# A change to a kernel

A Trainium2 kernel in Tile for eight cores. Each change is traced through the code before it is run; then its result is given, and at the end why.

## The inputs

From the reference program:

~~~python
D_MODEL = 1024
BATCH = 1
SEQ = 512
DEPTH = 2
HEAD_DIM = 64
A_GROUPS = ((128, 1), (512, 4), (2048, 16))
A_HEADS_PER_GROUP = 4
A_HEADS = A_HEADS_PER_GROUP * len(A_GROUPS)
A_WIDTH = A_HEADS * HEAD_DIM
B_HEADS = D_MODEL // HEAD_DIM
B_WIDTH = B_HEADS * HEAD_DIM
N_A = DEPTH // 2
N_B = DEPTH - N_A
D_FF = 2816
CONV_W = 3
ROPE_DIM = HEAD_DIM // 4
ROPE_THETA = 500000.0
BLK = 128
EPS = 1e-6
NEG = -1e30
kernel_name = "yoco_dilated_fox_convffn_trunk"
_drawn_inputs = setup_float32
def setup_float32(seed: int = 0) -> dict:
    key = jax.random.key(0)
    ks = jax.random.split(key, 14)
    def nrm(k, shape, fan_in):
        return jax.random.normal(k, shape, jnp.float32) * fan_in ** -0.5
    return {
        "x": jax.random.normal(ks[0], (BATCH, SEQ, D_MODEL), jnp.float32),
        "norm_gains": 1.0 + 0.05 * jax.random.normal(ks[1], (DEPTH, 4, D_MODEL), jnp.float32),
        "w_qkv_a": nrm(ks[2], (N_A, D_MODEL, 3 * A_WIDTH), D_MODEL),
        "w_o_a": nrm(ks[3], (N_A, A_WIDTH, D_MODEL), A_WIDTH),
        "w_q_b": nrm(ks[4], (N_B, D_MODEL, B_WIDTH), D_MODEL),
        "w_o_b": nrm(ks[5], (N_B, B_WIDTH, D_MODEL), B_WIDTH),
        "kv_norm": 1.0 + 0.05 * jax.random.normal(ks[6], (D_MODEL,), jnp.float32),
        "w_kvf": nrm(ks[7], (D_MODEL, 2 * B_WIDTH + B_HEADS), D_MODEL),
        "b_f": 3.0 + 0.5 * jax.random.normal(ks[8], (B_HEADS,), jnp.float32),
        "w_up": nrm(ks[9], (DEPTH, D_MODEL, 2 * D_FF), D_MODEL),
        "conv_w": nrm(ks[10], (DEPTH, CONV_W, 2 * D_FF), CONV_W),
        "conv_b": 0.01 * jax.random.normal(ks[11], (DEPTH, 2 * D_FF), jnp.float32),
        "w_down": nrm(ks[12], (DEPTH, D_FF, D_MODEL), D_FF),
    }
def setup_float32(seed=0):
    import zlib
    import numpy as np
    out = dict(_drawn_inputs(seed))
    spreads = {}
    factors = {'conv_b': 4.734}
    for name, (base, spread) in spreads.items():
        noise = np.random.default_rng([zlib.crc32(name.encode()), seed]).standard_normal(out[name].shape)
        drawn = base * np.exp(spread * noise) if base else spread * noise
        out[name] = __import__('jax').numpy.asarray(drawn.astype(out[name].dtype))
    for name, factor in factors.items():
        out[name] = (out[name] * factor).astype(out[name].dtype)
    return out
def setup_inputs():
    return {k: jnp.asarray(v).astype(jnp.bfloat16) for k, v in setup_float32(0).items()}
~~~

## The kernel

This version passes the check below. Lines that stand in the diff are not repeated here, as marked.

~~~python
import numpy as np
import ml_dtypes
from concourse import bass, mybir
BF = mybir.dt.bfloat16
F32 = mybir.dt.float32
ACT = mybir.ActivationFunctionType
ALU = mybir.AluOpType
AX = mybir.AxisListType
P = 128
T = 512
D = 1024
KC = 8
TOK = 64
FF = 352
EPS = 1e-6
NEG = -1e30
GROUPS = [list(range(8))]
SUBS = ((0, 128), (128, 128), (256, 96))
def input_shard_spec():
    return {}
def _tables():
    u = np.arange(P)
    residues = {0: [0, 2, 1, 3], 1: [1, 3, 0, 2]}
    masks = np.zeros((2, P, 2, 768), np.float32)
    rope = np.zeros((2, P, 4, 2, 16), np.float32)
    inv = 500000.0 ** (-np.arange(0, 16, 2, dtype=np.float32) / 16)
    for par in range(2):
        res = residues[par]
        for e in range(2):
            tq = 4 * u[:, None] + res[e]
            for b in range(4):
                tk = 4 * u[None, :] + res[b]
                ok = (tq - tk >= 0) & (tq - tk <= 128)
                masks[par, :, e, b * P:(b + 1) * P] = np.where(ok, 0.0, NEG)
            tk = 4 * u[None, :] + res[e]
            causal = tq >= tk
            masks[par, :, e, 512:640] = np.where(causal, 0.0, NEG)
            same = (tq % 16) == (tk % 16)
            masks[par, :, e, 640:768] = np.where(causal & same, 0.0, NEG)
        for b in range(4):
            ang = (4 * u + res[b]).astype(np.float32)[:, None] * inv[None, :]
            c, s = np.cos(ang), np.sin(ang)
            rope[par, :, b, 0] = np.concatenate([c, c], -1)
            rope[par, :, b, 1] = np.concatenate([-s, s], -1)
    consts = np.zeros((P, 128 + 512 + 128), np.float32)
    sel = np.zeros((8, 64, 256), np.float32)
    for c in range(8):
        for hd in range(2):
            sel[c, [2 * c + hd, 32 + 2 * c + hd], hd * 128:(hd + 1) * 128] = -8.0
    consts[:, 0:128] = np.eye(P)
    consts[:, 128:256] = np.triu(np.ones((P, P)))
    consts[:, 256:640] = 1.0
    consts[:, 640:768] = np.where(u[None, :] > u[:, None], NEG, 0.0)
    bf = ml_dtypes.bfloat16
    return masks.reshape(2, P, 1536).astype(bf), rope.reshape(2, P, 128), consts.astype(bf), sel.astype(bf)
def kernel(tc, ins, outs):
    nc = tc.nc
    out = outs[0]
    masks_np, rope_np, consts_np, sel_np = _tables()
    sel_d = nc.inline_tensor(sel_np, name="sel_tab")
    masks_d = nc.inline_tensor(masks_np, name="masks_tab")
    rope_d = nc.inline_tensor(rope_np, name="rope_tab")
    consts_d = nc.inline_tensor(consts_np, name="consts_tab")
    pid = nc.sync.partition_id()
    par = pid % 2
    j = pid // 2
    from contextlib import ExitStack
    with ExitStack() as st:
        wp = st.enter_context(tc.sbuf_pool(name="wp", bufs=1))
        ps = st.enter_context(tc.psum_pool(name="ps", bufs=1))
        def psum(name, dtype=F32, banks=1):
            n = (512 if dtype == F32 else 1024) * banks
            return ps.tile([P, n], dtype, tag=f"ps{banks}", name=name, bufs=4 if banks == 1 else 2)
        def after(ins, fn):
            with tc.issue_after(ins.ins):
                return fn()
        EXPSET, GELUSET = "natural_log_exp_and_others", "gelu_apprx_tanh_and_others"
        nc.scalar.preload_act_table_set(EXPSET)
        def sb(shape, dtype, name):
            return wp.tile(shape, dtype, name=name)
        x = ins["x"][0]
        xv = x.rearrange("(u e p) d -> u e p d", e=2, p=2)
        cst = sb([P, 768], BF, "cst")
        nc.scalar.dma_start(out=cst[:], in_=consts_d[:, :])
        ident = cst[:, 0:128]
        utri = cst[:, 128:640]
        cmask = cst[:, 640:768]
        gains_in = sb([72, 128], BF, "gains_in")
# ... lines 89 to 95 stand in the diff
            pp = par if i < 2 else 1 - par
            nc.sync.dma_start(out=xt_in[i][:], in_=xv[:, i % 2, bass.ds(pp, 1), :].rearrange("u o d -> u (o d)"))
        load_x(0)
        load_x(1)
        rope = sb([P, 4, 2, 16], F32, "rope")
        load_x(2)
        load_x(3)
        for k in range(KC):
            nc.sync.dma_start(out=wqkv[:, k], in_=wq_src[:, k, :, bass.ds(j, 1), :].rearrange("p q o f -> p q (o f)"))
        nc.sync.dma_start(out=rope[:].rearrange("p a b c -> p (a b c)"), in_=rope_d[bass.ds(par, 1)].rearrange("o p f -> p (o f)"))
        mask0 = sb([P, 2, 768], BF, "mask0")
        nc.sync.dma_start(out=mask0[:].rearrange("p a b -> p (a b)"), in_=masks_d[bass.ds(par, 1)].rearrange("o p f -> p (o f)"))
        xown = sb([TOK, D], BF, "xown")
        nc.sync.dma_start(out=xown[:], in_=x[bass.ds(pid * TOK, TOK), :])
        woAB = wp.tile([P, 8, D], BF, tag="big", bufs=2, name="woAB")
        woA, woB = woAB[:, 0:4], woAB[:, 4:8]
        woa = ins["w_o_a"][0].rearrange("(g j f) d -> g f j d", g=3, j=4)
        nc.gpsimd.memset(woB[64:128], 0.0)
        nc.sync.dma_start(out=woA[0:64], in_=woa[0])
        nc.sync.dma_start(out=woA[64:128], in_=woa[1])
        nc.sync.dma_start(out=woB[0:64], in_=woa[2])
        cw_in = sb([16, FF], BF, "cw_in")
        nc.sync.dma_start(out=cw_in[0:12], in_=ins["conv_w"].rearrange("l j (h f) -> (l j h) f", h=2)[:, bass.ds(pid * FF, FF)])
        nc.sync.dma_start(out=cw_in[12:16], in_=ins["conv_b"].rearrange("l (h f) -> (l h) f", h=2)[:, bass.ds(pid * FF, FF)])
        dep_on = [None]
        def late_dma(**kw):
            d = nc.sync.dma_start(**kw)
            if dep_on[0] is not None:
                tc.add_manual_dep(d.ins, dep_on[0].ins.name, mybir.DependencyInfo(mybir.DependencyClass.Sync, mybir.DependencyReason.DATA), reason="defer")
            return d
        wup, wdn = [], []
        def load_ffn(l):
            w = sb([P, KC, 2, FF], BF, f"wup{l}")
            src = ins["w_up"][l].rearrange("(c p) (g f) -> p c g f", p=P, g=2)
            for k in range(0, KC, 4):
                for g in range(2):
                    late_dma(out=w[:, k:k + 4, g], in_=src[:, k:k + 4, g, bass.ds(pid * FF, FF)])
            d = sb([P, 3, D], BF, f"wdn{l}")
            for s, (o, n) in enumerate(SUBS):
                late_dma(out=d[0:n, s], in_=ins["w_down"][l][bass.ds(pid * FF + o, n), :])
            wup.append(w)
            wdn.append(d)
        load_ffn(0)
        wk = sb([P, KC, P], BF, "wk")
        wv = sb([P, KC, P], BF, "wv")
        wf = sb([P, KC, 16], BF, "wf")
        sel = sb([64, 256], BF, "sel")
        wq = sb([P, KC, P], BF, "wq")
        wob = wp.tile([P, 8, D], BF, tag="big", bufs=2, name="wob")
        def load_layer1():
            late_dma(out=sel[:], in_=sel_d[bass.ds(pid, 1)].rearrange("o p f -> p (o f)"))
            kvf = ins["w_kvf"].rearrange("(c p) f -> p c f", p=P)
            late_dma(out=wv[:], in_=kvf[:, :, bass.ds(pid * P + D, P)])
            late_dma(out=wf[:], in_=kvf[:, :, 2 * D:2 * D + 16])
            late_dma(out=wk[:], in_=kvf[:, :, bass.ds(pid * P, P)])
            late_dma(out=wq[:], in_=ins["w_q_b"][0].rearrange("(c p) f -> p c f", p=P)[:, :, bass.ds(pid * P, P)])
            late_dma(out=bfb[:], in_=ins["b_f"].rearrange("(o f) -> o f", o=1).to_broadcast([P, 16]))
            late_dma(out=wob[:], in_=ins["w_o_b"][0].rearrange("(c p) f -> p c f", p=P))
            load_ffn(1)
        onesD = sb([P, P], BF, "onesD")
        nc.vector.memset(onesD[:], 1.0 / D)
        pg = psum("pg", BF)
        nc.tensor.transpose(pg[:, 0:72], gains_in[:], ident[0:72, 0:72])
        gt = sb([P, 72], F32, "gt")
        nc.vector.tensor_copy(gt[:], pg[:, 0:72])
        def gain(l, n, k):
            i = (l * 4 + n) * 8 + k
            return gt[:, i:i + 1]
        def gain_row(l, n):
            i = (l * 4 + n) * 8
# ... lines 166 to 177 stand in the diff
            nc.scalar.activation(rstd0[:, i:i + 1], rstd0[:, i:i + 1], ACT.Exp, scale=-0.5)
            pt = psum("pt", BF)
            for k in range(KC):
                nc.tensor.transpose(pt[:, k * P:(k + 1) * P], xt_in[i][:, k * P:(k + 1) * P], ident)
            nc.vector.tensor_copy(xT[:, 0:4, i, :], pt[:, 0:512].rearrange("p (k t) -> p k t", k=4))
            nc.scalar.copy(xT[:, 4:8, i, :], pt[:, 512:1024].rearrange("p (k t) -> p k t", k=4))
        qk = [sb([P, 6, 64], BF, f"qk{i}") for i in range(2)] + [sb([P, 1, 64], BF, f"qk{i}") for i in (2, 3)]
        v = [sb([P, 3, 64], BF, f"v{i}") for i in range(2)] + [sb([P, 1, 64], BF, f"v{i}") for i in (2, 3)]
        QZ = sb([P, 2, 256], BF, "QZ")
        nc.gpsimd.memset(QZ[:], 0.0)
        Q2 = sb([64, 256], BF, "Q2")
        K2 = sb([64, 256], BF, "K2")
        KA = sb([P, 256], BF, "KA")
        KO = sb([P, 256], BF, "KO")
        nc.gpsimd.memset(KO[64:128], 0.0)
        def rope_apply(i, n, koff):
            r = qk[i][:, koff:koff + n, 0:16]
            t1 = sb([P, n, 16], F32, f"t1_{i}")
            t2 = sb([P, n, 16], F32, f"t2_{i}")
            c = rope[:, i, 0, :].unsqueeze(1).to_broadcast([P, n, 16])
            s0 = rope[:, i, 1, 0:8].unsqueeze(1).to_broadcast([P, n, 8])
            s1 = rope[:, i, 1, 8:16].unsqueeze(1).to_broadcast([P, n, 8])
            nc.vector.tensor_tensor(t1[:], r, c, ALU.mult)
# ... lines 201 to 213 stand in the diff
                pt = psum("ptq", BF)
                nc.tensor.transpose(pt[:, 0:128], qk[i][:, 0:2, :].rearrange("p a b -> p (a b)"), ident)
                nc.tensor.transpose(pt[:, 128:256], qk[i][:, 3:5, :].rearrange("p a b -> p (a b)"), ident)
                nc.tensor.transpose(pt[0:64, 256:384], qk[i][:, 2, :], ident)
                nc.tensor.transpose(pt[0:64, 384:512], qk[i][:, 5, :], ident)
                cs = slice(i * P, (i + 1) * P)
                nc.vector.tensor_copy(QZ[0:64, 0, cs], pt[0:64, 0:128])
                nc.scalar.copy(QZ[64:128, 1, cs], pt[64:128, 0:128])
                nc.vector.tensor_copy(KA[:, cs], pt[:, 128:256])
# ... lines 223 to 230 stand in the diff
                pt = psum("ptq", BF)
                nc.tensor.transpose(pt[0:64, 0:128], qk[i][:, 0, :], ident)
                nc.vector.tensor_copy(KO[0:64, (i - 2) * P:(i - 1) * P], pt[0:64, 0:128])
        def softmax_probs(S, heads, width, tagn, ncol):
            nm = wp.tile([P, 2], F32, tag="nm", bufs=4, name=f"nm{tagn}")
            S3 = S.rearrange("p (h w) -> p h w", h=heads)
            nc.vector.reduce_max(nm[:, 0:heads], S3[:, :, 0:width], axis=AX.X)
            nc.vector.tensor_scalar(nm[:, 0:heads], nm[:, 0:heads], -0.125, None, ALU.mult)
            pe = wp.tile([P, 1024], BF, tag="pe", bufs=3, name=f"pe{tagn}")
            pe3 = pe[:, 0:heads * ncol].rearrange("p (h w) -> p h w", h=heads)
            L = wp.tile([P, 2], F32, tag="L", bufs=4, name=f"L{tagn}")
            last = None
            dgs = []
            for hd in range(heads):
                last = nc.scalar.activation(pe3[:, hd, 0:width], S3[:, hd, 0:width], ACT.Exp, bias=nm[:, hd:hd + 1],
                                            scale=0.125, accum_out=L[:, hd:hd + 1])
                nc.vector.reciprocal(L[:, hd:hd + 1], L[:, hd:hd + 1])
                dg = wp.tile([P, P], BF, tag="dg", bufs=6, name=f"dg{tagn}{hd}")
                nc.vector.tensor_scalar(dg[:], ident, L[:, hd:hd + 1], None, ALU.mult)
                dgs.append(dg)
            return pe3, dgs
        def transpose_probs(dst, pe2, dg, blocks, tagn, eng):
            pT = psum(f"pT{tagn}")
            for n, b in enumerate(blocks):
                nc.tensor.matmul(pT[:, n * P:(n + 1) * P], pe2[:, b * P:(b + 1) * P], dg[:], start=True, stop=True)
            nb = len(blocks)
            src = pT[:, 0:nb * P].rearrange("p (b q) -> p b q", b=nb)
            if eng == 0:
# ... lines 259 to 265 stand in the diff
            cs = slice(e * P, (e + 1) * P)
            nc.tensor.matmul(S[:, 0:512], ident, mask0[:, e, 0:512], start=True, stop=False)
            nc.tensor.matmul(S[:, 512:768], ident, mask0[:, e, 512:768], start=True, stop=False)
            nc.tensor.matmul(S[:, 0:256], QZ[:, 0, cs], KA[:], start=False, stop=False)
            nc.tensor.matmul(S[:, 256:512], QZ[:, 0, cs], KO[:], start=False, stop=True)
            nc.tensor.matmul(S[:, 512:640], QZ[:, 1, cs], KA[:, cs], start=False, stop=False)
            nc.tensor.matmul(S[:, 640:768], Q2[:, cs], K2[:, cs], start=False, stop=True)
            Ss.append(S)
        PR = [softmax_probs(Ss[e][:], 1, 768, f"a{e}", 1024) for e in range(2)]
        for e in range(2):
            pe3, dgs = PR[e]
            transpose_probs(PT0[:, e, 0:3], pe3[:, 0], dgs[0], (0, 1, 2), f"a{e}", 0)
            transpose_probs(PT0[:, e, 3:6], pe3[:, 0], dgs[0], (3, 4, 5), f"b{e}", 1)
        O = psum("O", banks=2)
        for b in range(4):
            nc.tensor.matmul(O[0:64, 0:256], v[b][:, 0, :], PT0[:, :, b, :], start=(b == 0), stop=(b == 3))
        for e in range(2):
            nc.tensor.matmul(O[64:128, e * P:(e + 1) * P], v[e][:, 1, :], PT0[:, e, 4, :], start=True, stop=True, skip_group_check=True)
        for e in range(2):
            nc.tensor.matmul(O[0:64, 512 + e * P:512 + (e + 1) * P], v[e][:, 2, :], PT0[:, e, 5, :], start=True, stop=True, skip_group_check=True)
        SA = sb([P, 8, 2, 32], BF, "SA")
        RA = sb([P, 8, 2, 32], BF, "RA")
        nc.gpsimd.memset(SA[64:128, :, 1], 0.0)
        for e in range(2):
            nc.vector.tensor_copy(SA[:, :, 0, e * 16:(e + 1) * 16], O[:, e * P:(e + 1) * P].rearrange("p (s u) -> p s u", s=8))
            nc.scalar.copy(SA[0:64, :, 1, e * 16:(e + 1) * 16], O[0:64, 512 + e * P:512 + (e + 1) * P].rearrange("p (s u) -> p s u", s=8))
        def a2a(dst, src, pattern, **k):
            with tc.collective(replica_groups=GROUPS, shared_outs=[dst], sems=1) as cc:
                inc = cc.remote_dma_broadcast_einops(dst, src, remote_sem=cc.sems[0], **{k.get("kind", "rearrange"): pattern})
                cc.wait_inc(cc.sems[0], inc, acquire=[dst])
        a2a(RA[:].rearrange("p r a b -> p r (a b)"), SA[:].rearrange("p r a b -> p r (a b)"), "R p S f -> S p R f")
        h = sb([P, KC, TOK], F32, "h")
        px = psum("px", BF)
        for k in range(KC):
            nc.tensor.transpose(px[:, k * TOK:(k + 1) * TOK], xown[:, k * P:(k + 1) * P], ident[0:TOK, 0:TOK])
        nc.vector.tensor_copy(h[:].rearrange("p k t -> p (k t)"), px[:, 0:512])
        pcw = psum("pcw", BF)
        cwt = sb([P, 3, 16], F32, "cwt")
        for s, (o, n) in enumerate(SUBS):
            nc.tensor.transpose(pcw[0:n, s * 16:(s + 1) * 16], cw_in[:, o:o + n], ident[0:16, 0:16])
            nc.vector.tensor_copy(cwt[0:n, s, :], pcw[0:n, s * 16:(s + 1) * 16])
        mix = psum("mix")
        for m in range(KC):
            for jj in range(4):
                for a, w in ((0, woA), (1, woB)):
                    rhs = RA[:, 2 * jj:2 * jj + 2, a, :].rearrange("p r (e u) -> p u e r", e=2)
# ... lines 312 to 375 stand in the diff
                up(order[1], range(0, 4))
                first_up[0] = up(order[0], range(4, 8))
                up(order[1], range(4, 8))
                for key in order[2:]:
# ... lines 380 to 436 stand in the diff
        fl = sb([TOK, 16], F32, "fl")
        fa = sb([TOK, 16], F32, "fa")
        nc.vector.tensor_tensor(fl[:], pf[0:TOK, 0:16], bfb[0:TOK], ALU.add)
        nc.vector.scalar_tensor_tensor(fa[:], fl[:], -1.0, fl[:], ALU.mult, ALU.max)
        nc.scalar.activation(fa[:], fa[:], ACT.Exp, scale=-1.0)
        nc.scalar.activation(fa[:], fa[:], ACT.Ln, bias=1.0)
        nc.vector.scalar_tensor_tensor(fl[:], fl[:], 0.0, fa[:], ALU.min, ALU.subtract)
        lf = sb([TOK, 2, 16], BF, "lf")
        nc.vector.tensor_copy(lf[:, 0], fl[:])
        nc.vector.tensor_tensor(lf[:, 1], fl[:], lf[:, 0], ALU.subtract)
        pc = psum("pc")
        for hl in range(2):
            nc.tensor.matmul(pc[0:16, 0:TOK], lf[:, hl, :], utri[0:TOK, 0:TOK], start=(hl == 0), stop=(hl == 1))
        cl = sb([16, TOK], F32, "cl")
        nc.vector.tensor_copy(cl[:], pc[0:16, 0:TOK])
        CL = sb([16, 8, TOK], F32, "CL")
        a2a(CL[:], cl[:], "R p f -> S p R f", kind="repeat")
        off = sb([16, 9], F32, "off")
        zero8 = sb([16, 8], F32, "zero8")
        nc.vector.memset(zero8[:], 0.0)
        nc.vector.memset(off[:, 0:1], 0.0)
        nc.vector.tensor_tensor_scan(off[:, 1:9], CL[:, :, TOK - 1], zero8[:], 0.0, ALU.add, ALU.add)
        nc.vector.tensor_tensor(CL[:], CL[:], off[:, 0:8].unsqueeze(2).to_broadcast([16, 8, TOK]), ALU.add)
        crow = sb([64, T], BF, "crow")
        nc.gpsimd.memset(crow[:], 0.0)
        clf = CL[:].rearrange("p r t -> p (r t)")
        nc.vector.tensor_copy(crow[0:16], clf)
        nc.vector.tensor_tensor(crow[32:48], clf, crow[0:16], ALU.subtract)
        V1 = sb([P, 4, P], BF, "V1")
        VT = sb([P, T], BF, "VT")
# ... lines 467 to 489 stand in the diff
        def scores(i):
            W = (i + 1) * P
# ... lines 492 to 498 stand in the diff
        def values(i, pr):
            pe3, dgs = pr
            PT = wp.tile([P, 2, 4, P], BF, tag="PT", bufs=2, name=f"PT{i}")
            for hd in range(2):
                transpose_probs(PT[:, hd, 0:i + 1], pe3[:, hd], dgs[hd], range(i + 1), f"c{i}{hd}", hd)
            for hd in range(2):
                for b in range(i + 1):
                    nc.tensor.matmul(o1[hd * 64:(hd + 1) * 64, i * P:(i + 1) * P], V1[:, b, hd * 64:(hd + 1) * 64], PT[:, hd, b, :],
                                     start=(b == 0), stop=(b == i), skip_group_check=True)
            nc.vector.tensor_copy(SB[:, 2 * i:2 * i + 2, :], o1[:, i * P:(i + 1) * P].rearrange("p (s t) -> p s t", s=2))
        pr3 = scores(3)
        pr2 = scores(2)
        values(3, pr3)
        pr1 = scores(1)
        values(2, pr2)
        pr0 = scores(0)
        values(1, pr1)
        values(0, pr0)
        a2a(RB[:], SB[:], "R p S f -> S p R f")
        mix = psum("mix1")
# ... lines 519 to 535 stand in the diff
~~~

## The check

Each version is built for the chip and then run in the instruction-level simulator with its race detector on. The run must end, and the outputs must be finite and agree with the reference within bounds. A version can fail by a data race, a semaphore race, a deadlock, NaN or inf, wrong values, a read of memory that it has not written, or a refusal by the build. The simulator fills memory that was never written with NaN and refuses most reads of bytes that still belong to an earlier tile. Tile gives a tile its slot at its first write; tiles of one tag take their slots in the order in which the code first writes them, while other ready work may be reordered; a deadlock over slots is found when the kernel is built. The race detector takes semaphore waits and drains, with what follows from them, as order. Queue order serves between TensorE's matmuls and transposes, except in the row-tile case below; on another engine it does not order a compute instruction's write after an earlier compute instruction's read, whatever the distance. It also counts as data races, when nothing orders them, two engines on one PSUM bank and 32-partition quadrant, reads included; two matmuls from different row tiles of one tiling mode into one bank and quadrant; and two Pool instructions in which different Q7 cores both read or both write the same 16 partitions, the cores being counted from each operand's start partition. A wait on an engine's compute instruction covers its earlier compute instructions. Most reads of SBUF or PSUM bytes last written under another tensor's name are refused, padding included.

## Change 1, to the kernel above

~~~diff
--- before.py
+++ after.py
@@ -89,7 +89,7 @@
         nc.scalar.dma_start(out=gains_in[0:64], in_=ins["norm_gains"].rearrange("l n (c p) -> (l n c) p", p=P))
         nc.scalar.dma_start(out=gains_in[64:72], in_=ins["kv_norm"].rearrange("(c p) -> c p", p=P))
         bfb = sb([P, 16], BF, "bfb")
-        xt_in = [sb([P, D], BF, f"x{i}") for i in range(4)]
+        xt_in = [wp.tile([P, D], BF, tag=f"xt{i}", name=f"x{i}") for i in range(4)]
         wqkv = sb([P, KC, 9, 64], BF, "wqkv")
         wq_src = ins["w_qkv_a"][0].rearrange("(c p) (q j f) -> p c q j f", p=P, q=9, j=4)
         def load_x(i):
@@ -166,12 +166,15 @@
             return gt[:, i:i + 8]
         for k in range(KC):
             nc.vector.tensor_scalar(wqkv[:, k], wqkv[:, k], gain(0, 0, k), None, ALU.mult)
+        def fold_up(l):
+            for k in range(KC):
+                nc.gpsimd.tensor_scalar(wup[l][:, k], wup[l][:, k], gain(l, 2, k), None, ALU.mult)
         rstd0 = sb([P, 4], F32, "rstd0")
         epst = sb([P, 1], F32, "epst")
         nc.vector.memset(epst[:], EPS)
         ssq0 = sb([P, 4], F32, "ssq0")
         sqj = sb([P, D], BF, "sqj")
-        xT = sb([P, KC, 4, P], BF, "xT")
+        xT = wp.tile([P, KC, 4, P], BF, tag="xTt", name="xT")
         for i in range(4):
             nc.scalar.activation(sqj[:], xt_in[i][:], ACT.Square, accum_out=ssq0[:, i:i + 1])
             nc.scalar.activation(rstd0[:, i:i + 1], ssq0[:, i:i + 1], ACT.Ln, bias=epst[:], scale=1.0 / D)
@@ -201,13 +204,17 @@
             nc.vector.tensor_tensor(t2[:, :, 0:8], qk[i][:, koff:koff + n, 8:16], s0, ALU.mult)
             nc.vector.tensor_tensor(t2[:, :, 8:16], qk[i][:, koff:koff + n, 0:8], s1, ALU.mult)
             nc.vector.tensor_tensor(r, t1[:], t2[:], ALU.add)
+        pqs = [psum("pq", banks=2) for _ in range(2)] + [psum("pqo") for _ in range(2)]
+        for k in range(KC):
+            for i in range(4):
+                if i < 2:
+                    nc.tensor.matmul(pqs[i][:, 0:384], xT[:, k, i, :], wqkv[:, k, 0:6, :], start=(k == 0), stop=(k == KC - 1))
+                    nc.tensor.matmul(pqs[i][:, 512:704], xT[:, k, i, :], wqkv[:, k, 6:9, :], start=(k == 0), stop=(k == KC - 1))
+                else:
+                    nc.tensor.matmul(pqs[i][:, 0:128], xT[:, k, i, :], wqkv[:, k, 3:7:3, :], start=(k == 0), stop=(k == KC - 1))
         for i in range(4):
-            pq = psum("pq", banks=2) if i < 2 else psum("pqo")
+            pq = pqs[i]
             if i < 2:
-                for k in range(KC):
-                    nc.tensor.matmul(pq[:, 0:384], xT[:, k, i, :], wqkv[:, k, 0:6, :], start=(k == 0), stop=(k == KC - 1))
-                for k in range(KC):
-                    nc.tensor.matmul(pq[:, 512:704], xT[:, k, i, :], wqkv[:, k, 6:9, :], start=(k == 0), stop=(k == KC - 1))
                 nc.scalar.activation(qk[i][:].rearrange("p a b -> p (a b)"), pq[:, 0:384], ACT.Copy, scale=rstd0[:, i:i + 1])
                 nc.vector.tensor_scalar(v[i][:].rearrange("p a b -> p (a b)"), pq[:, 512:704], rstd0[:, i:i + 1], None, ALU.mult)
                 rope_apply(i, 6, 0)
@@ -223,8 +230,6 @@
                 nc.scalar.copy(Q2[:, cs], pt[0:64, 256:384])
                 nc.vector.tensor_copy(K2[:, cs], pt[0:64, 384:512])
             else:
-                for k in range(KC):
-                    nc.tensor.matmul(pq[:, 0:128], xT[:, k, i, :], wqkv[:, k, 3:7:3, :], start=(k == 0), stop=(k == KC - 1))
                 nc.scalar.activation(qk[i][:, 0, :], pq[:, 0:64], ACT.Copy, scale=rstd0[:, i:i + 1])
                 nc.vector.tensor_scalar(v[i][:, 0, :], pq[:, 64:128], rstd0[:, i:i + 1], None, ALU.mult)
                 rope_apply(i, 1, 0)
@@ -259,7 +264,7 @@
                 nc.vector.tensor_copy(dst, src)
             else:
                 nc.scalar.copy(dst, src)
-        PT0 = sb([P, 2, 6, P], BF, "PT0")
+        PT0 = wp.tile([P, 2, 6, P], BF, tag="G", bufs=2, name="PT0")
         Ss = []
         for e in range(2):
             S = psum("S", banks=2)
@@ -312,64 +317,56 @@
                     nc.tensor.matmul(mix[:, m * TOK:(m + 1) * TOK], w[:, jj, m * P:(m + 1) * P], rhs,
                                      start=(jj == 0 and a == 0), stop=(jj == 3 and a == 1))
         last_exp = [None]
-        def rstd_of(src, name):
-            sq = wp.tile([P, KC, TOK], BF, tag="sq", bufs=2, name=f"sq{name}")
-            nc.scalar.activation(sq[:].rearrange("p k t -> p (k t)"), src, ACT.Square)
+        def rstd_of(srcs, name):
             pm = psum(f"pm{name}")
-            for k in range(KC):
-                nc.tensor.matmul(pm[:, 0:TOK], onesD[:], sq[:, k, :], start=(k == 0), stop=(k == KC - 1))
+            for q, src in enumerate(srcs):
+                sq = wp.tile([P, 4, TOK], BF, tag="sq", bufs=4, name=f"sq{name}{q}")
+                nc.scalar.activation(sq[:], src, ACT.Square)
+                for k in range(4):
+                    nc.tensor.matmul(pm[:, 0:TOK], onesD[:], sq[:, k, :], start=(q == 0 and k == 0), stop=(q == 1 and k == 3))
             r = wp.tile([P, TOK], F32, tag="rstd", bufs=2, name=f"rs{name}")
             nc.scalar.activation(r[:], pm[:, 0:TOK], ACT.Ln, bias=epst[:])
             last_exp[0] = nc.scalar.activation(r[:], r[:], ACT.Exp, scale=-0.5)
             return r
-        def bc_g(l, n):
-            return gain_row(l, n).unsqueeze(2).to_broadcast([P, KC, TOK])
-        def bc_t(r):
-            return r[:].unsqueeze(1).to_broadcast([P, KC, TOK])
-        def add_normed(src, l, n, name):
+        def add_gather(src, l, n, name):
             src3 = src.rearrange("p (k t) -> p k t", k=KC)
-            mg = wp.tile([P, KC, TOK], F32, tag="mg", bufs=2, name=f"mg{name}")
-            r = rstd_of(src, name)
-            nc.vector.tensor_tensor(mg[:], src3, bc_g(l, n), ALU.mult)
-            nc.vector.tensor_tensor(mg[:], mg[:], bc_t(r), ALU.mult)
+            halves = [slice(0, 4), slice(4, 8)]
+            r = rstd_of([src3[:, ks] for ks in halves], name)
+            mg = wp.tile([P, KC, TOK], F32, tag="mg", bufs=1, name=f"mg{name}")
+            hb = wp.tile([P, KC, TOK], BF, tag="hb", bufs=2, name=f"hb{name}")
+            for ks in halves:
+                nc.vector.tensor_tensor(mg[:, ks], src3[:, ks], gain_row(l, n)[:, ks].unsqueeze(2).to_broadcast([P, 4, TOK]), ALU.mult)
+            rb = r[:].unsqueeze(1).to_broadcast([P, 4, TOK])
+            for ks in halves:
+                nc.vector.tensor_tensor(mg[:, ks], mg[:, ks], rb, ALU.mult)
+                nc.vector.tensor_tensor(hb[:, ks], h[:, ks], mg[:, ks], ALU.add)
             nc.vector.tensor_tensor(h[:], h[:], mg[:], ALU.add)
-        def normed(l, n, name, dst):
-            r = rstd_of(h[:].rearrange("p k t -> p (k t)"), name)
-            if n is None:
-                for q in range(2):
-                    ks = slice(4 * q, 4 * q + 4)
-                    nc.vector.tensor_tensor(dst[:, ks], h[:, ks], r[:].unsqueeze(1).to_broadcast([P, 4, TOK]), ALU.mult)
-            else:
-                hg = wp.tile([P, KC, TOK], F32, tag="hg", bufs=2, name=f"hg{name}")
-                nc.vector.tensor_tensor(hg[:], h[:], bc_g(l, n), ALU.mult)
-                for q in range(2):
-                    ks = slice(4 * q, 4 * q + 4)
-                    nc.vector.tensor_tensor(dst[:, ks], hg[:, ks], r[:].unsqueeze(1).to_broadcast([P, 4, TOK]), ALU.mult)
-        def gather_hn(l, n, name):
-            hn = wp.tile([P, KC, TOK], BF, tag="hn", bufs=2, name=f"hn{name}")
-            normed(l, n, name, hn)
+            r2 = rstd_of([hb[:, ks] for ks in halves], name + "n")
             XT = [wp.tile([P, 8, 4 * TOK], BF, tag=f"XT{q}", bufs=2, name=f"XT{name}{q}") for q in range(2)]
-            with tc.collective(replica_groups=GROUPS, shared_outs=[XT[0][:], XT[1][:]], sems=2) as cc:
-                for q in range(2):
-                    inc = cc.remote_dma_broadcast_einops(XT[q][:], hn[:, 4 * q:4 * q + 4].rearrange("p k t -> p (k t)"),
-                                                         remote_sem=cc.sems[q], repeat="R p f -> S p R f")
-                    cc.wait_inc(cc.sems[q], inc, acquire=[XT[q][:]])
-            return XT, hn
+            R2 = wp.tile([P, 8, TOK], F32, tag="R2", bufs=2, name=f"R2{name}")
+            with tc.collective(replica_groups=GROUPS, shared_outs=[XT[0][:], XT[1][:], R2[:]], sems=3) as cc:
+                incs = []
+                for q, (dst, sr) in enumerate(((XT[0], hb[:, 0:4].rearrange("p k t -> p (k t)")), (XT[1], hb[:, 4:8].rearrange("p k t -> p (k t)")), (R2, r2[:]))):
+                    incs.append(cc.remote_dma_broadcast_einops(dst[:], sr, remote_sem=cc.sems[q], repeat="R p f -> S p R f"))
+                for q, dst in enumerate((XT[0], XT[1], R2)):
+                    cc.wait_inc(cc.sems[q], incs[q], acquire=[dst[:]])
+            return XT, R2[:].rearrange("p r t -> p (r t)"), hb, r2
         def xt_k(XT, k):
             return XT[k // 4][:, :, (k % 4) * TOK:(k % 4 + 1) * TOK]
         first_up = [None]
-        def ffn(l, XT):
+        def ffn(l, XT, R2, token_major):
             G = wp.tile([P, 3, T], BF, tag="G", bufs=2, name=f"G{l}")
             after(last_exp[0], lambda: nc.scalar.preload_act_table_set(GELUSET))
-            order = [(sx, half) for sx in range(3) for half in range(2)]
+            order = [(sx, half, (0, T)) for sx in range(3) for half in range(2)][:5] + [(2, 1, (0, 256)), (2, 1, (256, 512))]
             pus = {}
             def up(key, ks):
-                sx, half = key
+                sx, half, (t0, t1) = key
                 o, n = SUBS[sx]
                 if key not in pus:
-                    pus[key] = psum(f"pu{l}{sx}{half}")
+                    pus[key] = psum(f"pu{l}{sx}{half}{t0}")
                 for k in ks:
-                    mm = nc.tensor.matmul(pus[key][0:n, 0:T], wup[l][:, k, half, o:o + n], xt_k(XT, k), start=(k == 0), stop=(k == KC - 1))
+                    rhs = xt_k(XT, k)[:, t0 // TOK:t1 // TOK]
+                    mm = nc.tensor.matmul(pus[key][0:n, 0:t1 - t0], wup[l][:, k, half, o:o + n], rhs, start=(k == 0), stop=(k == KC - 1))
                 return mm
             with tc.manual_schedule(engines={mybir.EngineType.PE}):
                 up(order[0], range(0, 4))
@@ -380,57 +377,78 @@
                     up(key, range(KC))
             gel = None
             for key in order:
-                sx, half = key
+                sx, half, (t0, t1) = key
                 o, n = SUBS[sx]
+                w = t1 - t0
                 def cw(jx):
                     return cwt[0:n, sx, (l * 3 + jx) * 2 + half:(l * 3 + jx) * 2 + half + 1]
                 cb = cwt[0:n, sx, 12 + l * 2 + half:13 + l * 2 + half]
-                pu = pus[key]
-                t = wp.tile([P, T], F32, tag="cv", bufs=3, name=f"cv{l}{sx}{half}")
-                nc.scalar.activation(t[0:n], pu[0:n, 0:T], ACT.Copy, scale=cw(2))
-                nc.vector.scalar_tensor_tensor(t[0:n, 1:T], pu[0:n, 0:T - 1], cw(1), t[0:n, 1:T], ALU.mult, ALU.add)
-                nc.vector.scalar_tensor_tensor(t[0:n, 2:T], pu[0:n, 0:T - 2], cw(0), t[0:n, 2:T], ALU.mult, ALU.add)
+                if t0 == 0:
+                    ap = wp.tile([P, T], F32, tag="ap", bufs=3, name=f"ap{l}{sx}{half}")
+                nc.vector.tensor_tensor(ap[0:n, t0:t1], pus[key][0:n, 0:w], R2[0:n, t0:t1], ALU.mult)
+                t = wp.tile([P, T], F32, tag="cv", bufs=3, name=f"cv{l}{sx}{half}{t0}")
+                nc.scalar.activation(t[0:n, 0:w], ap[0:n, t0:t1], ACT.Copy, scale=cw(2))
+                a1, a0 = max(t0, 1), max(t0, 2)
+                nc.vector.scalar_tensor_tensor(t[0:n, a1 - t0:w], ap[0:n, a1 - 1:t1 - 1], cw(1), t[0:n, a1 - t0:w], ALU.mult, ALU.add)
+                nc.vector.scalar_tensor_tensor(t[0:n, a0 - t0:w], ap[0:n, a0 - 2:t1 - 2], cw(0), t[0:n, a0 - t0:w], ALU.mult, ALU.add)
                 if half == 0:
                     gel = wp.tile([P, T], BF, tag="gel", bufs=2, name=f"gel{l}{sx}")
                     gi = nc.scalar.activation(gel[0:n], t[0:n], ACT.Gelu_apprx_tanh, bias=cb)
                 else:
-                    nc.vector.scalar_tensor_tensor(G[0:n, sx], t[0:n], cb, gel[0:n], ALU.add, ALU.mult)
+                    nc.vector.scalar_tensor_tensor(G[0:n, sx, t0:t1], t[0:n, 0:w], cb, gel[0:n, t0:t1], ALU.add, ALU.mult)
             after(gi, lambda: nc.scalar.preload_act_table_set(EXPSET))
+            SRs = [wp.tile([P, 8, 2, TOK], BF, tag="SR", bufs=4, name=f"SR{l}{ch}") for ch in range(4)]
+            RRs = [wp.tile([P, 8, 2 * TOK], BF, tag="RR", bufs=4, name=f"RR{l}{ch}") for ch in range(4)]
+            pds = {}
+            def down(m, sxs):
+                if m // 2 not in pds:
+                    pds[m // 2] = psum(f"pd{l}{m}", banks=2)
+                pd = pds[m // 2][:, (m % 2) * 512:(m % 2) * 512 + 512]
+                for sx in sxs:
+                    n = SUBS[sx][1]
+                    nc.tensor.matmul(pd, wdn[l][0:n, sx, m * P:(m + 1) * P], G[0:n, sx], start=(sx == 0), stop=(sx == 2))
+                if sxs[-1] == 2:
+                    src = pd.rearrange("p (s t) -> p s t", s=8)
+                    if m % 2 == 0:
+                        nc.vector.tensor_copy(SRs[m // 2][:, :, 0, :], src)
+                    else:
+                        nc.scalar.copy(SRs[m // 2][:, :, 1, :], src)
+            with tc.manual_schedule(engines={mybir.EngineType.PE}):
+                for m in range(4):
+                    down(m, (0, 1))
+                for m in range(4):
+                    down(m, (2,))
+                for m in range(4, 8):
+                    down(m, (0, 1, 2))
+            with tc.collective(replica_groups=GROUPS, shared_outs=[RR[:] for RR in RRs], sems=4) as cc:
+                incs = [cc.remote_dma_broadcast_einops(RRs[ch][:], SRs[ch][:].rearrange("p s m t -> p s (m t)"), remote_sem=cc.sems[ch],
+                                                       rearrange="R p S f -> S p R f") for ch in range(4)]
+                for ch in range(4):
+                    cc.wait_inc(cc.sems[ch], incs[ch], acquire=[RRs[ch][:]])
+            if token_major:
+                f = [psum(f"f{l}{q}") for q in range(2)]
+                with tc.manual_schedule(engines={mybir.EngineType.PE}):
+                    for m in range(8):
+                        for r in range(8):
+                            nc.tensor.matmul(f[m // 4][0:TOK, (m % 4) * P:(m % 4 + 1) * P], RRs[m // 2][:, r, (m % 2) * TOK:(m % 2 + 1) * TOK], ident,
+                                             start=(r == 0), stop=(r == 7), skip_group_check=True)
+                return f
             f = psum(f"f{l}")
-            RRs = []
             with tc.manual_schedule(engines={mybir.EngineType.PE}):
-                for hf in range(2):
-                    SR = wp.tile([P, 8, 4, TOK], BF, tag="SR", bufs=2, name=f"SR{l}{hf}")
-                    RR = wp.tile([P, 8, 256], BF, tag="RR", bufs=2, name=f"RR{l}{hf}")
-                    RRs.append(RR)
-                    for mm in range(4):
-                        m = hf * 4 + mm
-                        pd = psum(f"pd{l}{m}")
-                        for sx, (o, n) in enumerate(SUBS):
-                            nc.tensor.matmul(pd[:, 0:T], wdn[l][0:n, sx, m * P:(m + 1) * P], G[0:n, sx], start=(sx == 0), stop=(sx == 2))
-                        src = pd[:, 0:T].rearrange("p (s t) -> p s t", s=8)
-                        if mm % 2 == 0:
-                            nc.vector.tensor_copy(SR[:, :, mm, :], src)
-                        else:
-                            nc.scalar.copy(SR[:, :, mm, :], src)
-                    a2a(RR[:], SR[:].rearrange("p s m t -> p s (m t)"), "R p S f -> S p R f")
-                for hf in range(2):
+                for ch in range(4):
                     for r in range(8):
-                        nc.tensor.matmul(f[:, hf * 256:(hf + 1) * 256], ident, RRs[hf][:, r, :], start=(r == 0), stop=(r == 7), skip_group_check=True)
+                        nc.tensor.matmul(f[:, ch * 128:(ch + 1) * 128], ident, RRs[ch][:, r, :], start=(r == 0), stop=(r == 7), skip_group_check=True)
             return f
-        add_normed(mix[:, 0:512], 0, 1, "m0")
-        XT, _ = gather_hn(0, 2, "f0")
-        f = ffn(0, XT)
+        fold_up(0)
+        XT, R2, _, _ = add_gather(mix[:, 0:512], 0, 1, "m0")
+        f = ffn(0, XT, R2, False)
         dep_on[0] = first_up[0]
         load_layer1()
-        add_normed(f[:, 0:512], 0, 3, "e0")
-        XT, hn1 = gather_hn(1, None, "a1")
-        for k in range(KC):
-            nc.vector.tensor_scalar(wv[:, k], wv[:, k], gt[:, 64 + k:65 + k], None, ALU.mult)
-            nc.vector.tensor_scalar(wk[:, k], wk[:, k], gt[:, 64 + k:65 + k], None, ALU.mult)
-            nc.vector.tensor_scalar(wq[:, k], wq[:, k], gain(1, 0, k), None, ALU.mult)
-        for k in range(KC):
-            nc.vector.tensor_scalar(wf[:, k], wf[:, k], gt[:, 64 + k:65 + k], None, ALU.mult)
+        for w, g in ((wf, gt[:, 64:72]), (wv, gt[:, 64:72]), (wk, gt[:, 64:72]), (wq, gain_row(1, 0))):
+            nc.gpsimd.tensor_tensor(w[:], w[:], g.unsqueeze(2).to_broadcast([P, KC, w.shape[2]]), ALU.mult)
+        XT, R2, hb1, r1 = add_gather(f[:, 0:512], 0, 3, "e0")
+        hn1 = sb([P, KC, TOK], BF, "hn1")
+        nc.vector.tensor_tensor(hn1[:], hb1[:], r1[:].unsqueeze(1).to_broadcast([P, KC, TOK]), ALU.mult)
         pf = psum("pf")
         for k in range(KC):
             nc.tensor.matmul(pf[0:TOK, 0:16], hn1[:, k, :], wf[:, k, :], start=(k == 0), stop=(k == KC - 1))
@@ -467,23 +485,21 @@
         pv = psum("pv")
         for k in range(KC):
             nc.tensor.matmul(pv[:, 0:T], wv[:, k, :], xt_k(XT, k), start=(k == 0), stop=(k == KC - 1))
-        nc.vector.tensor_copy(VT[:], pv[:, 0:T])
+        nc.vector.tensor_tensor(VT[:], pv[:, 0:T], R2, ALU.mult)
         pvt = psum("pvt", BF)
         for i in range(4):
             nc.tensor.transpose(pvt[:, i * P:(i + 1) * P], VT[:, i * P:(i + 1) * P], ident)
         nc.scalar.copy(V1[:].rearrange("p i d -> p (i d)"), pvt[:, 0:T])
         K1 = sb([P, T], BF, "K1")
-        QZ1 = sb([P, 2, T], BF, "QZ1")
-        nc.gpsimd.memset(QZ1[:], 0.0)
+        Q1 = sb([P, T], BF, "Q1")
         pk = psum("pk")
         for k in range(KC):
             nc.tensor.matmul(pk[:, 0:T], wk[:, k, :], xt_k(XT, k), start=(k == 0), stop=(k == KC - 1))
-        nc.scalar.copy(K1[:], pk[:, 0:T])
+        nc.vector.tensor_tensor(K1[:], pk[:, 0:T], R2, ALU.mult)
         pq = psum("pq1")
         for k in range(KC):
             nc.tensor.matmul(pq[:, 0:T], wq[:, k, :], xt_k(XT, k), start=(k == 0), stop=(k == KC - 1))
-        nc.vector.tensor_copy(QZ1[0:64, 0], pq[0:64, 0:T])
-        nc.scalar.copy(QZ1[64:128, 1], pq[64:128, 0:T])
+        nc.vector.tensor_tensor(Q1[:], pq[:, 0:T], R2, ALU.mult)
         SB = sb([P, 8, TOK], BF, "SB")
         RB = sb([P, 8, TOK], BF, "RB")
         o1 = psum("o1")
@@ -492,7 +508,7 @@
             S = psum(f"S1{i}", banks=2)
             for hd in range(2):
                 c0 = hd * 512
-                nc.tensor.matmul(S[:, c0:c0 + W], QZ1[:, hd, i * P:(i + 1) * P], K1[:, 0:W], start=True, stop=False)
+                nc.tensor.matmul(S[:, c0:c0 + W], Q1[hd * 64:(hd + 1) * 64, i * P:(i + 1) * P], K1[hd * 64:(hd + 1) * 64, 0:W], start=True, stop=False)
                 nc.tensor.matmul(S[:, c0:c0 + W], sel[:, hd * P:(hd + 1) * P], crow[:, 0:W], start=False, stop=False)
                 nc.tensor.matmul(S[:, c0 + i * P:c0 + W], ident, cmask, start=False, stop=True)
             return softmax_probs(S[:], 2, W, f"b{i}", 512)
@@ -519,17 +535,38 @@
         for m in range(KC):
             for r in range(8):
                 nc.tensor.matmul(mix[:, m * TOK:(m + 1) * TOK], wob[:, r, m * P:(m + 1) * P], RB[:, r, :], start=(r == 0), stop=(r == 7))
-        add_normed(mix[:, 0:512], 1, 1, "m1")
-        XT, _ = gather_hn(1, 2, "f1")
-        f = ffn(1, XT)
-        add_normed(f[:, 0:512], 1, 3, "e1")
-        hb = sb([P, KC, TOK], BF, "hb")
-        nc.vector.tensor_copy(hb[:], h[:])
-        po = psum("po", BF)
-        for k in range(KC):
-            nc.tensor.transpose(po[0:TOK, k * P:(k + 1) * P], hb[:, k, :], ident)
-        orow = sb([TOK, D], BF, "orow")
-        nc.vector.tensor_copy(orow[:], po[0:TOK, 0:D])
-        oall = wp.tile([TOK, 8, D], BF, tag="big", bufs=2, name="oall")
-        a2a(oall[:], orow[:], "R p f -> S p R f", kind="repeat")
-        nc.sync.dma_start(out=out[0].rearrange("(r p) d -> p r d", r=8), in_=oall[:])
+        fold_up(1)
+        XT, R2, hb2, _ = add_gather(mix[:, 0:512], 1, 1, "m1")
+        f = ffn(1, XT, R2, True)
+        grow = wp.tile([TOK, D], BF, tag="xt2", name="grow")
+        nc.scalar.dma_start(out=grow[:], in_=ins["norm_gains"][1, 3:4, :].to_broadcast([TOK, D]))
+        hlo = sb([P, KC, TOK], BF, "hlo")
+        nc.gpsimd.tensor_tensor(hlo[:], h[:], hb2[:], ALU.subtract)
+        tail = wp.tile([P, 2, D], F32, tag="xTt", name="tail")
+        htok, fg = tail[0:TOK, 0], tail[0:TOK, 1]
+        for q in range(2):
+            ph = psum(f"ph{q}")
+            for k in range(4):
+                for n, hh in enumerate((hb2, hlo)):
+                    nc.tensor.matmul(ph[0:TOK, k * P:(k + 1) * P], hh[:, q * 4 + k, :], ident, start=(n == 0), stop=(n == 1))
+            nc.scalar.copy(htok[:, q * 512:(q + 1) * 512], ph[0:TOK, :])
+        ss = sb([TOK, 2], F32, "ss")
+        rf = sb([TOK, 1], F32, "rf")
+        for q in range(2):
+            cs = slice(q * 512, (q + 1) * 512)
+            nc.scalar.activation(sqj[0:TOK, cs], f[q][0:TOK, :], ACT.Square, accum_out=ss[:, q:q + 1])
+            nc.vector.tensor_tensor(fg[:, cs], f[q][0:TOK, :], grow[:, cs], ALU.mult)
+        nc.vector.tensor_tensor(rf[:], ss[:, 0:1], ss[:, 1:2], ALU.add)
+        nc.scalar.activation(rf[:], rf[:], ACT.Ln, bias=epst[0:TOK], scale=1.0 / D)
+        nc.scalar.activation(rf[:], rf[:], ACT.Exp, scale=-0.5)
+        orow = wp.tile([TOK, 2, 512], BF, tag="xt3", name="orow")
+        oall = wp.tile([TOK, 2, 8, 512], BF, tag="big", bufs=2, name="oall")
+        for q in range(2):
+            cs = slice(q * 512, (q + 1) * 512)
+            nc.vector.scalar_tensor_tensor(orow[:, q], fg[:, cs], rf[:], htok[:, cs], ALU.mult, ALU.add)
+        with tc.collective(replica_groups=GROUPS, shared_outs=[oall[:, 0], oall[:, 1]], sems=2) as cc:
+            incs = [cc.remote_dma_broadcast_einops(oall[:, q], orow[:, q], remote_sem=cc.sems[q], repeat="R p f -> S p R f") for q in range(2)]
+            for q in range(2):
+                cc.wait_inc(cc.sems[q], incs[q], acquire=[oall[:, q]])
+        for q in range(2):
+            nc.sync.dma_start(out=out[0].rearrange("(r p) d -> p r d", r=8)[:, :, q * 512:(q + 1) * 512], in_=oall[:, q])
~~~

### Trace

1. Hunks in order.
- `xt_in`, `xT` get named tags `xt{i}` and `xTt` so that `grow`, `orow` and `tail` can take their slots.
- `fold_up` scales `wup[l]` on Pool.
- The QKV projections become k-outer over `pqs`: two `ps2` tiles and two `ps1` tiles.
- `PT0` moves into tag `G`.
- `rstd_of` works on halves; `add_gather` sends unnormalised bf16 `hb` plus F32 `r2` under three semaphores.
- `ffn` multiplies by `R2` into `ap`, and splits the last key at column 256.
- The down projection uses four two-bank `pds`, four `SR`/`RR`, four semaphores, and optionally token-major output.
- Layer-1 weights are scaled on Pool; V, K and Q get `R2` on evacuation.
- `QZ1` is replaced by `Q1`, and `scores` contracts 64 partitions per head.
- The tail is token-major, with a split final gather.

2. Slots of `pqs`. `ps2` has two slots: `pqs[0]` and `pqs[1]` are first written at k=0, i=0 and 1. `pqs[2]` and `pqs[3]` take two of the four `ps1` slots, leaving two for `ptq`. At k=0, 3 and 7 each group writes its own bank: columns 0:384 in one, 512:704 in the next. No other `start` falls into those banks, so interleaving groups clears nobody's bits. Every product contracts 128 rows. The evacuation lines are unchanged, so this closes.

3. `PT0` in `G`. `[2,6,128]` and `[3,512]` are both 1536 elements, 3072 bytes. Order is PT0, G0, G1 over two slots; G1 waits for the readers of PT0. For `sx=2` only `G[0:96, 2]` is written, and `down` reads `G[0:n, sx]` with n=96, so no stale partition is read.

4. `rstd_of`. `pm` takes eight matmuls: `start` at q=0,k=0, `stop` at q=1,k=3. The sources are PSUM halves or `hb` halves, one tensor input per ScalarE instruction. `rstd` slots run m0, m0n, e0, e0n, m1; `r1` is e0n, and `hn1` reads it before m1n needs that slot. `hb` runs m0, e0, m1, so `hb1` and `hb2` differ in slot. `mg` has one slot, and its last reader is the `h[:]` add.

5. Is the norm still the same value? `hb` is bf16 of h+mg, and `r2` is identical on all partitions because `onesD` is full. `fold_up` uses `gain(l, 2, k)` on row chunk k, matching the removed `gather_hn(l, 2)`. `wf`, `wv` and `wk` take columns 64:72, and `wq` takes `gain_row(1, 0)`. Values agree.

6. Pool additions. `fold_up`, the weight products and `hlo` all touch SBUF only, from partition 0 over 128 partitions, so each core keeps its own 16. The in-place operand is read and written elementwise. The DMAs into those tiles are tracked dependencies.

7. The up projection has seven `pu` tiles over four `ps1` slots. The fifth, (2,0), waits for the `ap` product of (0,0), which depends only on `pu`, R2 and a free `ap`. With `ap` at three slots, each is released by its convolution; no cycle. Key (2,1,0,256): `t[1:256]` gets `ap[0:255]`, and `t[2:256]` gets `ap[0:254]`. Key (2,1,256,512): a1=a0=256, `t[0:256]` gets `ap[255:511]` and then `ap[254:510]`, in the same `ap` whose 0:256 was written by the previous key. Lengths match.

8. The down projection. m=0..3 opens `pds[0]` and `pds[1]`, one bank per m; `sx=2` then closes each. m=4 needs the slot of `pds[0]`, released by the VectorE copy of bank 0 and the ScalarE copy of bank 1. Those copies need only matmuls already queued, so there is no deadlock. The four sends use four distinct semaphores, each waited once. Channel-major `f` columns `ch*128` hold m=2ch and 2ch+1, as `SRs` lays them out. Token-major uses `RRs[..]` as a 128×64 stationary operand against `ident`, giving 64×128. Correct.

9. Now `scores`, where a contraction changed size: `Q1[hd * 64:(hd + 1) * 64, ...]` against `K1[hd * 64:(hd + 1) * 64, 0:W]`, `start=True`. Take i=3, W=512. For hd=0: operands on partitions 0:64, output in bank 0 of S. Next is `sel[:, 0:128]` against `crow[:, 0:512]`; both tensors are `[64, ...]`, so also partitions 0:64, also bank 0. Same row tile, queue order serves.

10. For hd=1, c0=512: `Q1[64:128]` and `K1[64:128]` sit in the row tile at 64, output S columns 512:1024, all four quadrants of bank 1. Immediately behind it comes `sel[:, 128:256]` with `crow`, partitions 0:64, the row tile at 0, same output. Both contract 64 rows and write 128 columns, hence the same tiling mode. Is there any wait between them? The second needs `sel` and `crow`, produced by a DMA and by GpSimd and VectorE before; nothing waits for the first matmul. Both are TensorE, and Tile gives such a pair queue order only. The Trainium skill's PSUM page says different row tiles may not access one bank at the same time and leaves that ordering to software; on silicon such pairs collide or give wrong sums.

11. Did the removed code have this pair? `QZ1[:, hd, ...]` spanned 128 partitions with zero halves, so its matmul was a full-array one beside a 64-row `sel`: different tiling modes. The block removed was what kept both heads out of a second row tile. Could `ident, cmask` separate the pair? It follows both, so no. The pair recurs for i=3,2,1,0.

12. The remaining tail. `tail` is 8192 bytes, as is `xT`; `grow` and `orow` fit 2048-byte slots; `oall` is 16 KiB as before. `htok`, `fg`, `ss` and `rf` are written on 0:64 before they are read. ScalarE and VectorE both read `f[q]`, one tensor, and Tile serialises that bank. Final halves use separate semaphores. SBUF gains `ap` and `R2` and loses `hg`, one `mg`, `PT0` and half of `QZ1`; growth is small.

13. Weighing. Everything up to layer-1 attention closes. The hd=1 pair into bank 1, row tile 64 followed by row tile 0 with no wait, is present on every schedule that keeps this accumulation order, and queue order does not count across row tiles of one tiling mode in one bank and quadrant. The forecast is a data race reported at the first `scores` call.

Verdict before the run: it fails with a data race (chance of passing: 5 in 100).

### Result

The version failed with a data race.

~~~text
concourse.bass_interp.WorkerRaceCondition: Worker process crashed during simulation: 1 (exit code 1), 3 (exit code 1), 4 (exit code 1), 5 (exit code 1), 6 (exit code 1), 7 (exit code 1), 8 (exit code 1)
Worker 1 raised bass_rust.PsumBankConflict: PSUM bank conflict (core 0): PE WRITE(S13_943) and the earlier PE WRITE(S13_943) both use PSUM bank 7, partitions 0-31, and nothing orders them: the earlier instruction is PE instruction #768 and engine PE is only synchronized with PE instructions through #760. PSUM collision: two Tensor Engine matmuls from different row tiles (stationary operands at SBUF partitions 64 and 0, tiling mode 64x128) write the same PSUM bank quadrant (partitions 0-127 and 0-127) without ordering. The PE array runs different row tiles of one tiling mode concurrently; on tr [cut]
Prior Instruction I-947 :  PE Matmult out=[dt.float32@S13_943_set+512:[[1024, 128], [1, 512]]] in=[dt.bfloat16@K1_918_set+32768:[[512, 64], [1, 512]], dt.bfloat16@Q1_919_set+33152:[[512, 64], [1, 128]]] start_tensor_calc=True stop_tensor_calc=False tile_size=(64, 128) tile_position=(64, 0) ldweights=False  layer=timed_kernel
Current Instruction I-948 :  PE Matmult out=[dt.float32@S13_943_set+512:[[1024, 128], [1, 512]]] in=[dt.bfloat16@crow_896_set:[[512, 64], [1, 512]], dt.bfloat16@sel_152_set+128:[[256, 64], [1, 128]]] start_tensor_calc=False stop_tensor_calc=False tile_size=(64, 128) tile_position=(0, 0) ldweights=False  layer=timed_kernel
Prior Instruction Traceback:
File "kernel.py", line 525, in kernel
pr3 = scores(3)
File "kernel.py", line 511, in scores
nc.tensor.matmul(S[:, c0:c0 + W], Q1[hd * 64:(hd + 1) * 64, i * P:(i + 1) * P], K1[hd * 64:(hd + 1) * 64, 0:W], start=True, stop=False)
~~~

## Trying a fix

Steps 9 and 10 of the trace found this fault. `I-947` is the `Q1`/`K1` matmul at position (64, 0), `I-948` is `crow` with `sel` at (0, 0), both in mode 64x128, at offset 512 of `S13_943`, bank 7. The repair takes the bias product out of that mode: 128 rows, zeros below row 64.

~~~diff
--- before.py
+++ after.py
@@ -44,5 +44,5 @@
             rope[par, :, b, 1] = np.concatenate([-s, s], -1)
     consts = np.zeros((P, 128 + 512 + 128), np.float32)
-    sel = np.zeros((8, 64, 256), np.float32)
+    sel = np.zeros((8, P, 256), np.float32)
     for c in range(8):
         for hd in range(2):
@@ -140,5 +140,5 @@
         wv = sb([P, KC, P], BF, "wv")
         wf = sb([P, KC, 16], BF, "wf")
-        sel = sb([64, 256], BF, "sel")
+        sel = sb([P, 256], BF, "sel")
         wq = sb([P, KC, P], BF, "wq")
         wob = wp.tile([P, 8, D], BF, tag="big", bufs=2, name="wob")
@@ -476,5 +476,5 @@
         nc.vector.tensor_tensor_scan(off[:, 1:9], CL[:, :, TOK - 1], zero8[:], 0.0, ALU.add, ALU.add)
         nc.vector.tensor_tensor(CL[:], CL[:], off[:, 0:8].unsqueeze(2).to_broadcast([16, 8, TOK]), ALU.add)
-        crow = sb([64, T], BF, "crow")
+        crow = sb([P, T], BF, "crow")
         nc.gpsimd.memset(crow[:], 0.0)
         clf = CL[:].rearrange("p r t -> p (r t)")
~~~

Each half of S then sees one 64-row product, always from the same row tile, and full-array products behind it. The version before the change already mixed 64-row and 128-row products in these banks and passed. The DMA fills all of `sel` and the memset all of `crow`, so the added rows are finite zeros; bytes per partition stay the same. The main risk is a second fault in the token-major tail, which the stopped run never reached. Chance of passing: 84 in 100.

The patched version passed the check.

The pass confirms that widening `sel` and `crow` ends the reported pair, and that the second `ffn` and the tail hold in the simulator; the patched version was not run on a chip. It cures the fault: each bank of S now has 64-row products from one row tile only. The `Q1` split stays. The bias product gives up its 64-row form and carries zero rows; no other printed place needs the same repair.

## Why change 1 failed

The deciding rule is in the message and in the Trainium skill's PSUM page: different row tiles may not access one bank at the same time, and software must order them. In the passing kernel `QZ1` spanned 128 partitions, so no second 64-row tile met `sel`. A chip would be harmed: the page measured error 1004 at four or more columns per matmul for such pairs.

The trace in hindsight. The forecast was right. Steps 9 to 11 decided it and hold, step 11's contrast with the full-array `QZ1` matmul included.

Step 12 is false at "SBUF gains `ap` and `R2` and loses `hg`, one `mg`, `PT0` and half of `QZ1`": it also gains `hlo`, `hn1`, two `hb` slots and the small `ss` and `rf`, and loses the two `hn` slots and the old untagged `hb` and `orow`. "growth is small" is false too: per partition about 14336 bytes are gained and 15360 lost, so the use falls by about 1 KiB. No space fault was reported.

The failing version built, so no deadlock over slots was found in it. Its run stopped in layer-1 attention. The patched version keeps the lines of the second `ffn`, with its use of `G`, and of the tail, and it passed, so the check found no second fault there.

To carry over. When a contraction is cut to a partition slice, list the row tile and tiling mode of every matmul that writes that bank and quadrant, whether or not it accumulates: two from different row tiles of one mode need a wait or other real order between them, and queue order is not enough.
